# Re-pacing the residual reload and last-gain load, the early top-k turns, and the final value-table matmuls

A Trainium2 kernel in raw Bass, reviewed for correctness before it was run.

## The reference

~~~python
import jax
import jax.numpy as jnp
from jax import lax
import numpy as np
D_MODEL = 2048
BATCH = 1
SEQ = 256
DEPTH = 2
MIX_WIDTH = D_MODEL
MLSTM_WIDTH = MIX_WIDTH // 2
MLSTM_HEADS = 4
MLSTM_DV = MLSTM_WIDTH // MLSTM_HEADS
MLSTM_DK = MLSTM_DV // 2
MLSTM_CHUNK = 64
POOL_WIDTH = MIX_WIDTH - MLSTM_WIDTH
POOL_WINDOWS = (2, 4, 8, 16)
POOL_GROUP = POOL_WIDTH // len(POOL_WINDOWS)
EVEN_SIZES = (MLSTM_HEADS * MLSTM_DK, MLSTM_HEADS * MLSTM_DK, MLSTM_WIDTH, MLSTM_WIDTH, MLSTM_HEADS, MLSTM_HEADS, POOL_WIDTH)
EVEN_IN = sum(EVEN_SIZES)
GLA_HEADS = 4
GLA_DK_TOTAL = D_MODEL // 2
GLA_DV_TOTAL = D_MODEL
GLA_DK = GLA_DK_TOTAL // GLA_HEADS
GLA_DV = GLA_DV_TOTAL // GLA_HEADS
GLA_GATE_RANK = 16
GLA_TAU = 16.0
GLA_CHUNK = 32
ODD_SIZES = (GLA_DK_TOTAL, GLA_DK_TOTAL, GLA_DV_TOTAL, GLA_DV_TOTAL, GLA_GATE_RANK)
ODD_IN = sum(ODD_SIZES)
PEER_KEYS = 128
PEER_EXPERTS = PEER_KEYS * PEER_KEYS
PEER_HEADS = 8
PEER_QDIM = 256
PEER_HALF = PEER_QDIM // 2
PEER_TOPK = 16
PEER_BLOCK = 128
N_EVEN = (DEPTH + 1) // 2
N_ODD = DEPTH // 2
EPS = 1e-6
kernel_name = 'hybrid_mlstm_pool_gla_peer'
def _split(z, sizes):
    return jnp.split(z, np.cumsum(sizes)[:-1].tolist(), axis=-1)
def rmsnorm(x, g):
    xf = x.astype(jnp.float32)
    y = xf * lax.rsqrt(jnp.mean(xf * xf, axis=-1, keepdims=True) + EPS)
    return (y * g.astype(jnp.float32)).astype(x.dtype)
def headnorm(x, g):
    H, d = x.shape[-2:]
    y = x * lax.rsqrt(jnp.mean(x * x, axis=-1, keepdims=True) + EPS)
    return y * g.astype(jnp.float32).reshape(H, d)
def _to_chunks(a, L):
    nc = a.shape[2] // L
    a = a.reshape(a.shape[:2] + (nc, L) + a.shape[3:])
    return jnp.moveaxis(a, 2, 0)
def _from_chunks(a):
    a = jnp.moveaxis(a, 0, 2)
    return a.reshape(a.shape[:2] + (a.shape[2] * a.shape[3],) + a.shape[4:])
def mlstm_chunkwise(q, k, v, i_pre, f_pre):
    f32 = jnp.float32
    B, H, S, DK = q.shape
    DV = v.shape[-1]
    L = MLSTM_CHUNK
    q = q.astype(f32)
    k = k.astype(f32) * (DK ** -0.5)
    v = v.astype(f32)
    ig = i_pre.astype(f32)
    lf = jax.nn.log_sigmoid(f_pre.astype(f32))
    causal = jnp.tril(jnp.ones((L, L), dtype=bool))
    def step(carry, inp):
        C, n, m = carry
        q_, k_, v_, i_, f_ = inp
        b = jnp.cumsum(f_, axis=-1)
        dmat = jnp.where(causal, b[..., :, None] - b[..., None, :] + i_[..., None, :], -jnp.inf)
        inter = b + m[..., None]
        m_t = jnp.maximum(jnp.max(dmat, axis=-1), inter)
        a_inter = jnp.exp(inter - m_t)
        s = jnp.einsum('bhtd,bhsd->bhts', q_, k_) * jnp.exp(dmat - m_t[..., None])
        num = jnp.einsum('bhts,bhsv->bhtv', s, v_) + a_inter[..., None] * jnp.einsum('bhvd,bhtd->bhtv', C, q_)
        den = jnp.sum(s, axis=-1) + a_inter * jnp.einsum('bhd,bhtd->bht', n, q_)
        h = num / jnp.maximum(jnp.abs(den), jnp.exp(-m_t))[..., None]
        bL = b[..., -1]
        dec = bL[..., None] - b + i_
        m_new = jnp.maximum(bL + m, jnp.max(dec, axis=-1))
        wk = jnp.exp(dec - m_new[..., None])
        sc = jnp.exp(bL + m - m_new)
        C_new = sc[..., None, None] * C + jnp.einsum('bhs,bhsv,bhsd->bhvd', wk, v_, k_)
        n_new = sc[..., None] * n + jnp.einsum('bhs,bhsd->bhd', wk, k_)
        return (C_new, n_new, m_new), h
    init = (jnp.zeros((B, H, DV, DK), f32), jnp.zeros((B, H, DK), f32), jnp.zeros((B, H), f32))
    xs = (_to_chunks(q, L), _to_chunks(k, L), _to_chunks(v, L), _to_chunks(ig, L), _to_chunks(lf, L))
    _, h = lax.scan(step, init, xs)
    return _from_chunks(h)
def multiscale_pool(p, w_pool, pool_scale):
    f32 = jnp.float32
    S = p.shape[1]
    pf = p.astype(f32)
    cs = jnp.pad(jnp.cumsum(pf, axis=1), ((0, 0), (1, 0), (0, 0)))
    t = jnp.arange(S)
    outs = []
    for g, w in enumerate(POOL_WINDOWS):
        sl = slice(g * POOL_GROUP, (g + 1) * POOL_GROUP)
        c = cs[..., sl]
        lo = jnp.maximum(t + 1 - w, 0)
        cnt = jnp.minimum(t + 1, w).astype(f32)
        mixed = (c[:, 1:] - c[:, lo]) / cnt[:, None] - pf[..., sl]
        outs.append(jnp.einsum('bsc,cd->bsd', mixed, w_pool[g].astype(f32)))
    y = jnp.concatenate(outs, axis=-1) * pool_scale.astype(f32)
    return y.astype(p.dtype)
def gla_chunkwise(q, k, v, log_a):
    f32 = jnp.float32
    B, H, S, DK = q.shape
    DV = v.shape[-1]
    L = GLA_CHUNK
    q = q.astype(f32) * (DK ** -0.5)
    k = k.astype(f32)
    v = v.astype(f32)
    la = log_a.astype(f32)
    causal = jnp.tril(jnp.ones((L, L), dtype=bool))
    def step(St, inp):
        q_, k_, v_, a_ = inp
        b = jnp.cumsum(a_, axis=-2)
        rel = jnp.where(causal[..., None], b[..., :, None, :] - b[..., None, :, :], -jnp.inf)
        att = jnp.einsum('bhtd,bhsd,bhtsd->bhts', q_, k_, jnp.exp(rel))
        o = jnp.einsum('bhts,bhsv->bhtv', att, v_) + jnp.einsum('bhtd,bhdv->bhtv', q_ * jnp.exp(b), St)
        bL = b[..., -1:, :]
        S_new = jnp.exp(bL[..., 0, :])[..., None] * St + jnp.einsum('bhsd,bhsv->bhdv', k_ * jnp.exp(bL - b), v_)
        return S_new, o
    xs = (_to_chunks(q, L), _to_chunks(k, L), _to_chunks(v, L), _to_chunks(la, L))
    _, o = lax.scan(step, jnp.zeros((B, H, DK, DV), f32), xs)
    return _from_chunks(o)
def even_mixer(h, w_in, b_igate, b_fgate, head_gain, w_pool, pool_scale, w_out):
    B, S, _ = h.shape
    H = MLSTM_HEADS
    z = h @ w_in
    q, k, v, o, ig, fg, p = _split(z, EVEN_SIZES)
    def heads(a, d):
        return a.reshape(B, S, H, d).transpose(0, 2, 1, 3)
    hm = mlstm_chunkwise(heads(q, MLSTM_DK), heads(k, MLSTM_DK), heads(v, MLSTM_DV),
                         (ig + b_igate).transpose(0, 2, 1), (fg + b_fgate).transpose(0, 2, 1))
    hm = headnorm(hm.transpose(0, 2, 1, 3), head_gain).reshape(B, S, MLSTM_WIDTH)
    hm = hm * jax.nn.sigmoid(o.astype(jnp.float32))
    hp = multiscale_pool(p, w_pool, pool_scale)
    y = jnp.concatenate([hm.astype(h.dtype), hp], axis=-1)
    return y @ w_out
def odd_mixer(h, w_in, w_gate, b_gate, head_gain, w_out):
    B, S, _ = h.shape
    H = GLA_HEADS
    z = h @ w_in
    q, k, v, r, gl = _split(z, ODD_SIZES)
    log_a = jax.nn.log_sigmoid((gl @ w_gate + b_gate).astype(jnp.float32)) / GLA_TAU
    def heads(a, d):
        return a.reshape(B, S, H, d).transpose(0, 2, 1, 3)
    o = gla_chunkwise(heads(q, GLA_DK), heads(k, GLA_DK), heads(v, GLA_DV), heads(log_a, GLA_DK))
    o = headnorm(o.transpose(0, 2, 1, 3), head_gain).reshape(B, S, GLA_DV_TOTAL)
    y = (o * jax.nn.silu(r.astype(jnp.float32))).astype(h.dtype)
    return y @ w_out
def peer_ffn(h, w_q, sub_keys, u_tab, v_tab):
    f32 = jnp.float32
    B, S, D = h.shape
    hb = h.reshape((B * S) // PEER_BLOCK, PEER_BLOCK, D)
    keys = sub_keys.astype(f32)
    def block(xb):
        T = xb.shape[0]
        q = (xb @ w_q).reshape(T, PEER_HEADS, 2, PEER_HALF).astype(f32)
        s = jnp.einsum('thpc,hpnc->thpn', q, keys)
        sv, si = lax.top_k(s, PEER_TOPK)
        cand = (sv[:, :, 0, :, None] + sv[:, :, 1, None, :]).reshape(T, PEER_HEADS, PEER_TOPK * PEER_TOPK)
        cv, ci = lax.top_k(cand, PEER_TOPK)
        e1 = jnp.take_along_axis(si[:, :, 0], ci // PEER_TOPK, axis=-1)
        e2 = jnp.take_along_axis(si[:, :, 1], ci % PEER_TOPK, axis=-1)
        eid = e1 * PEER_KEYS + e2
        g = jax.nn.softmax(cv, axis=-1)
        u = jnp.take(u_tab, eid, axis=0)
        a = jnp.einsum('td,thkd->thk', xb, u).astype(f32)
        coef = (g * jax.nn.gelu(a, approximate=False)).astype(xb.dtype)
        vv = jnp.take(v_tab, eid, axis=0)
        return jnp.einsum('thk,thkd->td', coef, vv)
    y = lax.map(block, hb)
    return y.reshape(B, S, D)
def setup_inputs(seed: int = 0) -> dict:
    key = jax.random.key(seed)
    ks = jax.random.split(key, 21)
    f32 = jnp.float32
    def nrm(k, shape, std):
        return jax.random.normal(k, shape, f32) * std
    def gain(k, shape):
        return 1.0 + 0.02 * jax.random.normal(k, shape, f32)
    return {
        'x': jax.random.normal(ks[0], (BATCH, SEQ, D_MODEL), f32),
        'e_norm': gain(ks[1], (N_EVEN, D_MODEL)),
        'e_w_in': nrm(ks[2], (N_EVEN, D_MODEL, EVEN_IN), D_MODEL ** -0.5),
        'e_b_igate': nrm(ks[3], (N_EVEN, MLSTM_HEADS), 0.1),
        'e_b_fgate': 3.0 + nrm(ks[4], (N_EVEN, MLSTM_HEADS), 0.5),
        'e_head_gain': gain(ks[5], (N_EVEN, MLSTM_WIDTH)),
        'e_w_pool': nrm(ks[6], (N_EVEN, len(POOL_WINDOWS), POOL_GROUP, POOL_GROUP), POOL_GROUP ** -0.5),
        'e_pool_scale': gain(ks[7], (N_EVEN, POOL_WIDTH)),
        'e_w_out': nrm(ks[8], (N_EVEN, MIX_WIDTH, D_MODEL), MIX_WIDTH ** -0.5),
        'o_norm': gain(ks[9], (N_ODD, D_MODEL)),
        'o_w_in': nrm(ks[10], (N_ODD, D_MODEL, ODD_IN), D_MODEL ** -0.5),
        'o_w_gate': nrm(ks[11], (N_ODD, GLA_GATE_RANK, GLA_DK_TOTAL), GLA_GATE_RANK ** -0.5),
        'o_b_gate': nrm(ks[12], (N_ODD, GLA_DK_TOTAL), 0.1),
        'o_head_gain': gain(ks[13], (N_ODD, GLA_DV_TOTAL)),
        'o_w_out': nrm(ks[14], (N_ODD, GLA_DV_TOTAL, D_MODEL), GLA_DV_TOTAL ** -0.5),
        'f_norm': gain(ks[15], (DEPTH, D_MODEL)),
        'f_w_q': nrm(ks[16], (DEPTH, D_MODEL, PEER_HEADS * PEER_QDIM), D_MODEL ** -0.5),
        'f_sub_keys': nrm(ks[17], (DEPTH, PEER_HEADS, 2, PEER_KEYS, PEER_HALF), PEER_HALF ** -0.5),
        'f_u': nrm(ks[18], (DEPTH, PEER_EXPERTS, D_MODEL), D_MODEL ** -0.5),
        'f_v': nrm(ks[19], (DEPTH, PEER_EXPERTS, D_MODEL), PEER_HEADS ** -0.5),
        'final_norm': gain(ks[20], (D_MODEL,)),
    }
def reference(x, e_norm, e_w_in, e_b_igate, e_b_fgate, e_head_gain, e_w_pool, e_pool_scale, e_w_out,
              o_norm, o_w_in, o_w_gate, o_b_gate, o_head_gain, o_w_out,
              f_norm, f_w_q, f_sub_keys, f_u, f_v, final_norm):
    for layer in range(DEPTH):
        j = layer // 2
        if layer % 2 == 0:
            x = x + even_mixer(rmsnorm(x, e_norm[j]), e_w_in[j], e_b_igate[j], e_b_fgate[j], e_head_gain[j],
                               e_w_pool[j], e_pool_scale[j], e_w_out[j])
        else:
            x = x + odd_mixer(rmsnorm(x, o_norm[j]), o_w_in[j], o_w_gate[j], o_b_gate[j], o_head_gain[j], o_w_out[j])
        x = x + peer_ffn(rmsnorm(x, f_norm[layer]), f_w_q[layer], f_sub_keys[layer], f_u[layer], f_v[layer])
    return rmsnorm(x, final_norm)
_drawn_inputs = setup_inputs
def setup_inputs(seed=0):
    import zlib
    import numpy as np
    out = dict(_drawn_inputs(seed))
    spreads = {}
    factors = {'e_b_igate': 200.0, 'o_head_gain': 28.488, 'final_norm': 23.652}
    for name, (base, spread) in spreads.items():
        noise = np.random.default_rng([zlib.crc32(name.encode()), seed]).standard_normal(out[name].shape)
        drawn = base * np.exp(spread * noise) if base else spread * noise
        out[name] = jnp.asarray(drawn.astype(out[name].dtype))
    for name, factor in factors.items():
        out[name] = (out[name] * factor).astype(out[name].dtype)
    return out
~~~

## The kernel before

This version passed the check below.

Parts that the change does not touch are left out, as marked.

~~~python
from contextlib import ExitStack
import concourse.bass as bass
import numpy as np
from concourse import mybir
F32 = mybir.dt.float32
F32R = mybir.dt.float32r
BF16 = mybir.dt.bfloat16
U32 = mybir.dt.uint32
ALU = mybir.AluOpType
ACT = mybir.ActivationFunctionType
AX = mybir.AxisListType
P = 128
D = 2048
T = 256
TB = T // P
KB = D // P
EPS = 1e-6
M_HEADS, M_DK, M_DV = 4, 128, 256
M_WIDTH = M_HEADS * M_DV
POOL_WINDOWS = (2, 4, 8, 16)
POOL_GROUP = 256
G_HEADS, G_DK, G_DV = 4, 256, 512
G_RANK = 16
G_TAU = 16.0
G_SUB = 16
N_KEYS = 128
HEADS = 8
TOPK = 16
ITEMS = TB * HEADS
DIRECT = N_KEYS // 2
SC_TOKENS = 16
SC_TURNS = T // SC_TOKENS
WPARTS = 3
PIECES = 8
PIECE = KB * T // PIECES
SC_FIRST = DIRECT // 4
V_TURN = 8
SLAB = 1024
RING = 4
HELD = 3
NEG = -1e30
PHASES = [("qk", 0, 16), ("v", 0, 16), ("p", 0, 16), ("o", 0, 16), ("out", 0, 32), ("wq", 0, 32),
          ("u", 0, 256), ("vt", 0, 256),
          ("qk", 1, 32), ("r", 1, 32), ("v", 1, 32), ("out", 1, 32), ("wq", 1, 32),
          ("u", 1, 256), ("vt", 1, 256)]
SLAB0, _n = {}, 0
for _name, _layer, _k in PHASES:
    SLAB0[_name, _layer] = _n
    _n += _k
BLOCK0, _n = {}, 0
for _name, _layer, _k in PHASES:
    BLOCK0[_name, _layer] = _n
    if _name == "u":
        _n += DIRECT
    elif _name not in ("v", "vt", "out"):
        _n += _k // 2
DENSE = [sum(k for n, l, k in PHASES if l == layer and n not in ("u", "vt")) for layer in range(2)]
XT, HT = 0, 4096
E_Q, E_K, E_V, E_SO = 8192, 9216, 10240, 12288
E_PAD, E_PW = 16, 16 + T
E_PT, E_S2, E_S4 = 14336, 16512, 18688
E_PE, E_MASK, E_WPOOL, E_ICNT, E_WG = 20864, 22400, 22912, 24960, 25984
E_ROWS, E_SEL = 26560, 28352
O_Q, O_K, O_V, O_R, O_B, O_KE, O_QE, O_ATT = 8192, 10240, 12288, 16384, 20480, 22528, 26624, 28672
O_KX, O_QX = O_KE + 2048, O_KE + 3072
O_WGATE, O_WGL, O_GLT = 26624, 27648, 27904
F_GAIN, F_SCALED, F_OUT = 8192, 10240, 12288
K_QS, K_TK, K_SC, K_KEYS = 20480, 20992, 24576, 30720
def decoder_kernel(nc, x_in, dense0, dense1, u0, u1, v_tab, keys, gains, last_gain, gates_in, w_pool, inv_count,
                   w_glow, w_gate, out):
    ctx = ExitStack()
    with ctx:
        def sb(name, shape, dt=F32):
            return ctx.enter_context(nc.sbuf_tensor(name, shape, dt))
        def S(name):
            return ctx.enter_context(nc.semaphore(name))
        spill = nc.dram_tensor("x_spill", (P, TB * D), F32).ap()
# ... lines 78 to 109 left out
        ps = ctx.enter_context(nc.psum_tensor("ps", [P, 8, 512], F32))
# ... lines 111 to 198 left out
        SCORES_AT, OUTPUTS_AT = (0, 1, 3, 5), (2, 4, 6, 7)
        V_BANKS = ((0, 1), (2, 7))
        O_BANK = 3
        def o_sum(h):
            return ps[:, 5 + h % 2, 0:T]
        GLA_AT = 1
        KE_BUFS = 4
        def ke_buf(g):
            return at(O_V + 1024 * (g % KE_BUFS), 1024, 8)
        G_PER = P // G_SUB
# ... lines 209 to 217 left out
        G_NORM = [0, 16, 32, 48]
        G_EH, G_PS, G_OH, G_BG = 64, 72, 80, 96
        N_CONSTS = 5
        POOL_CONSTS = 18
        IDENT_CONSTS = 4
        WG_W = 36
        BY_HALF = [(tb, c) for tb in range(TB) for c in range(4)]
        BY_GROUP = [(tb, c) for c in range(4) for tb in range(TB)]
        BY_BANK = [(tb, c) for c in range(2) for tb in range(TB)] + [(tb, c) for tb in range(TB) for c in (2, 3)]
        ROWS = {0: BY_HALF, 1: BY_GROUP, 2: BY_BANK, 3: BY_GROUP, 4: BY_BANK}
        FIRST_DONE = {k: max(n for n in range(8) if ROWS[k][n][0] == 0) + 1 for k in range(5)}
        OUT_BANKS = {0: ((2, 7), (0, 3)), 1: ((0, 1), (2, 7))}
# ... lines 230 to 236 left out
        CHUNKS = KB // 2
        FILL = {("h", 0): 0, ("y", 0): 1, ("k", 0): 2, ("h", 1): 3, ("y", 1): 4, ("k", 1): 5}
        block = ctx.enter_context(nc.Block())
        @block.sync
        def _(sp):
            for c in range(4):
                sp.dma_start(at(XT + 1024 * c, 1024), x_in[:, c // 2, 1024 * (c % 2):1024 * (c % 2 + 1)]).then_inc(s_x[c], 16)
            sp.dma_start(gain[:, :], gains).then_inc(s_gain, 16)
            def load(slot, n, src, wait=True):
                if wait:
                    sp.wait_ge(s_used, n - (RING - 1))
                sp.dma_start(w_raw[:, slot, :], src).then_inc(s_landed[slot], 16)
            for layer, (dense, u) in enumerate(((dense0, u0), (dense1, u1))):
# ... lines 250 to 278 left out
        def _(pool):
# ... lines 280 to 321 left out
            pool.wait_ge(s_g, 4)
            pool.memset(credit[:, :], 0.0).then_inc(s_sc, 1)
            pool.wait_ge(s_sc, 1)
            pool.memset(credit[:, :], 0.0).then_inc(s_sc_ps, 1)
            def whole(fill):
# ... lines 327 to 350 left out
                pool.tensor_tensor(at(O_QE, 2048).rearrange("p (g t) -> p g t", t=G_SUB), b3,
                                   b3[:, :, mid:mid + 1].broadcast_to([P, 128, G_SUB]), ALU.subtract).then_inc(s_karg, 1)
                for g in range(T // G_SUB):
                    s0, n = g // G_PER * P, G_SUB * (g % G_PER + 1)
                    ref = G_SUB * g + mid
                    if g == 2:
                        for o, t in ((O_QX, P), (O_KX, 0)):
                            pool.tensor_tensor(at(o, 1024, 8), b8[:, :, t:t + P],
                                               b8[:, :, P - 1:P].broadcast_to([P, 8, P]), ALU.subtract).then_inc(s_karg, 1)
                    if g >= KE_BUFS:
                        pool.wait_ge(s_att_ps, att_count(g - KE_BUFS))
                    pool.tensor_tensor(ke_buf(g)[:, :, 0:n], b8[:, :, s0:s0 + n],
                                       b8[:, :, ref:ref + 1].broadcast_to([P, 8, n]), ALU.subtract).then_inc(s_karg, 1)
            for layer in range(2):
                if layer == 1:
                    whole(FILL["h", 1])
                    exponents()
                pool.wait_ge(s_xadd, rows_added(2 * layer + 1, 8))
                for c in range(PIECES):
                    pool.wait_ge(s_used, SLAB0["wq", layer] + 3 * c + 1)
                    pool.dma_start(spill[:, PIECE * c:PIECE * (c + 1)], at(XT + PIECE * c, PIECE)).then_inc(s_spill, 16)
                pool.wait_ge(s_spill, 16 * PIECES * (layer + 1))
                pool.wait_ge(s_slots, layer + 1)
                pool.memset(at(DIRECT * T, (N_KEYS - DIRECT) * T), 1.0).then_inc(s_ones, 1)
                for c in range(PIECES):
                    pool.wait_ge(s_used, SLAB0["vt", layer] + 2 * KB + RING + 4 * c)
                    pool.dma_start(at(XT + PIECE * c, PIECE), spill[:, PIECE * c:PIECE * (c + 1)]).then_inc(s_reload, 16)
                if layer == 1:
                    pool.wait_ge(s_used, SLAB0["vt", 1] + N_KEYS + RING)
                    pool.dma_start(at(F_GAIN, D), last_gain).then_inc(s_last_gain, 16)
                if layer == 0:
                    pool.wait_ge(s_used, SLAB0["qk", 1])
                    pool.dma_start(at(O_WGL, 256), w_glow).then_inc(s_consts, 16)
                    pool.dma_start(big[0:G_RANK, O_WGATE:O_WGATE + 1024], w_gate).then_inc(s_consts, 16)
                    pool.dma_start(at(K_KEYS, 2048), keys[1]).then_inc(s_keys, 16)
        @block.scalar
        def _(act):
            pending = [None]
            count = [0]
            def chain(ins):
                ins.then_inc(s_act, 1)
                count[0] += 1
                act.wait_ge(s_act, count[0])
            def hi(slot, n):
                act.wait_ge(s_landed[slot], (n // RING + 1) * 16 if isinstance(n, int) else (n - slot) * 4 + 16)
                act.activation(w_hi[:, slot, :], w_raw[:, slot, :], ACT.Copy).then_inc(s_hi, 1)
            def flush():
                if pending[0]:
                    pending[0]()
                    pending[0] = None
            def ahead(n0):
                hi(0, n0)
                hi(1, n0 + 1)
                flush()
                hi(2, n0 + 2)
                hi(3, n0 + 3)
            def stream(name, layer, nblocks, evac, after=None):
# ... lines 408 to 411 left out
                def turn(i):
# ... lines 413 to 420 left out
                    if after:
                        after(i * 2 - 1)
                with act.Fori(1, nblocks // 2) as i:
                    turn(i)
                def last():
# ... lines 426 to 430 left out
            def block_to(name, layer, o, func=ACT.Copy, width=T, skip=0, scale=1.0, hi_part=None):
                n0 = SLAB0[name, layer]
                turnwise = [0]
                def evac(b):
# ... lines 435 to 437 left out
                    else:
                        par = 1 - turnwise[0] % 2
                        turnwise[0] += 1
                        dst = big[:, bass.ds(b * width + (o + skip), T)]
                    act.wait_ge(s_used, b * 2 + (n0 + 2))
                    act.activation(dst, bank(par, T), func, scale=scale).then_inc(s_evac, 1)
                return evac
            def v_groups(layer, ngroups, o, row):
                n0 = SLAB0["v", layer]
                for g in range(ngroups):
# ... lines 448 to 455 left out
                    def evac(g=g):
                        act.wait_ge(s_used, n0 + 8 * g + 8)
                        for tb in range(TB):
                            act.activation(at(o + row * tb + 512 * g, 512), bank(3 + 2 * (g % 2) + tb),
# ... lines 460 to 507 left out
            def even():
# ... lines 509 to 554 left out
                act.wait_ge(s_pool_out, 8)
                act.wait_ge(s_used, SLAB0["out", 0] - 1)
                for c in range(CHUNKS // 2):
                    chunk_hi(c)
# ... lines 559 to 564 left out
            def odd():
# ... lines 566 to 605 left out
                def v_evac(g):
                    act.wait_ge(s_used, SLAB0["v", 1] + 8 * g + 8)
                    for tb in range(TB):
                        act.activation(at(O_V + 2048 * tb + 512 * g, 512), bank(V_BANKS[g % 2][tb]),
# ... lines 610 to 615 left out
                for g in range(G_HEADS):
                    for q in range(8):
                        if g and q == 0:
                            v_evac(g - 1)
                        if g == G_HEADS - 1 and q == 6:
                            act.wait_ge(s_used, SLAB0["out", 1] - 2)
                            for c in range(6):
                                act.wait_ge(s_y, M_HEADS + c + 1)
# ... lines 624 to 640 left out
            def experts(layer):
# ... lines 642 to 645 left out
                def q_evac(b):
                    if isinstance(b, int):
                        par = b % 2
                    else:
                        par = 1 - q_turn[0] % 2
                        q_turn[0] += 1
                    act.wait_ge(s_used, b * 2 + (qbase + 2))
                    if not (isinstance(b, int) and b < 2 and layer == 0):
                        act.wait_ge(s_sc_ps, b + 16 * layer)
                    act.activation(at(K_QS + T * par, T), bank(par, T), ACT.Copy).then_inc(s_evac, 1)
                s_turn = [0]
                def sc_save(q):
                    if isinstance(q, int):
# ... lines 659 to 661 left out
                        act.wait_ge(s_sc_ps, 16 * layer + q + 2)
                        act.activation(sc[:, :, head, par, :], bank(2 + par, T, TB), ACT.Copy).then_inc(s_sc, 1)
                    else:
                        par = s_turn[0] % 2
# ... lines 666 to 668 left out
                        dst = src.rearrange("p (a n) -> p a n", n=P)[:, 0:17:16, :]
                        act.activation(dst, bank(2 + par, T, TB), ACT.Copy).then_inc(s_sc, 1)
                stream("wq", layer, 16, q_evac, after=sc_save)
                ahead(SLAB0["u", layer])
                ubase = SLAB0["u", layer]
                def ge(b, par, first=False):
                    act.wait_ge(s_used, b * 2 + (ubase + 2))
                    dst = at(b * T, T) if isinstance(b, int) else big[:, bass.ds(b * T, T)]
                    act.activation(dst, bank(par, T), ACT.Gelu).then_inc(s_evac, 1)
                act.wait_ge(s_spill, 16 * PIECES * (layer + 1))
                ge(0, 0)
                for s in range(4):
# ... lines 681 to 693 left out
                def inside(b, par):
                    act.wait_ge(s_used, b * 2 + (ubase + 2))
                    act.activation(bank(par, T), bank(par, T), ACT.Gelu).then_inc(s_gelu, 1)
                def mix_turn(i):
# ... lines 698 to 714 left out
                act.wait_ge(s_g, SC_TURNS * 4 * (layer + 1) + 4)
                act.wait_ge(s_used, vbase - 1)
                c_hi(0, 0)
                c_hi(1, 1)
# ... lines 719 to 747 left out
        def _(dve):
            count = [0]
            def chain(ins):
                ins.then_inc(s_vec, 1)
                count[0] = count[0] + 1
                dve.wait_ge(s_vec, count[0])
            def lo(slot, n):
                dve.wait_ge(s_hi, n + 1)
                dve.tensor_tensor(w_lo[:, slot, :], w_raw[:, slot, :], w_hi[:, slot, :].bitcast(F32),
                                  ALU.subtract).then_inc(s_lo, 1)
            def ahead(n0):
                for s in range(RING):
# ... lines 760 to 771 left out
            def residual(layer):
                n0 = SLAB0["out", layer]
                for s in range(RING, 32):
                    lo(s % RING, n0 + s)
                    if s % 8 == 3:
                        g = s // 8 - 1
                        dve.wait_ge(s_used, n0 + 8 * g + 8)
                        for tb in range(TB):
                            dve.tensor_tensor(xs(tb, g), xs(tb, g), bank(OUT_BANKS[layer][g % 2][tb]),
                                              ALU.add).then_inc(s_xadd, 1)
                k = 2 * layer + 1
                for tb in range(TB):
                    if tb == 0:
                        dve.wait_ge(s_ypart, 4 * layer + 1)
                    else:
                        dve.wait_ge(s_used, n0 + 32)
                    dve.tensor_tensor(xs(tb, 3), xs(tb, 3), bank(OUT_BANKS[layer][1][tb]), ALU.add).then_inc(s_xadd, 1)
                    deviation(k, tb)
# ... lines 790 to 902 left out
            def odd():
# ... lines 904 to 978 left out
                for g in range(G_HEADS):
                    for q in range(8):
# ... lines 981 to 983 left out
                        if g == 0 and q == 0:
                            causal()
                        if g and q in (4, 5):
                            head(g - 1, q - 4)
                        n = SLAB0["v", 1] + 8 * g + q + 4
                        lo(n % RING, n)
                head(G_HEADS - 1, 0)
                head(G_HEADS - 1, 1)
# ... lines 992 to 1037 left out
                    pick.rearrange("p (c k j) -> p c k j", c=2, j=TOPK),
                    pick.rearrange("p (c k j) -> p c k j", c=2, j=TOPK),
                    sif.rearrange("p (c j) -> p c j", c=2).unsqueeze(2).broadcast_to([P, 2, TOPK, TOPK]), ALU.mult))
                if isinstance(i, int):
                    de, dc = e12[:, :, i, :], cv[:, i, :]
                else:
                    de = e12[:, :, bass.ds(i, 1), :].rearrange("p c a k -> p c (a k)")
                    dc = cv[:, bass.ds(i, 1), :].rearrange("p a k -> p (a k)")
                yield lambda: tk_chain(dve.tensor_reduce(de, pick.rearrange("p (c k j) -> p c k j", c=2, j=TOPK), AX.X, ALU.add))
                yield lambda: tk_chain(dve.tensor_copy(dc, tv))
            def experts(layer):
                norm(2 * layer + 1, FILL["k", layer], SLAB0["wq", layer])
                ubase = SLAB0["u", layer]
                def topk_turn(item, n0, slabs):
                    steps = list(topk_steps(item))
                    dve.sem_clear(s_tk)
                    tk_count[0] = 0
                    per = -(-len(steps) // len(slabs))
                    for s in slabs:
                        lo(s % 4, n0 + s)
                        for _ in range(per):
                            if steps:
                                steps.pop(0)()
                qbase = SLAB0["wq", layer]
                with dve.Fori(1, 6) as i:
                    for s in range(RING):
                        lo(s, i * RING + (qbase + s))
                dve.wait_ge(s_sc, 16 * layer + 3)
                topk_turn(0, qbase + 24, range(8))
                ahead(ubase)
                dve.wait_ge(s_sc, 16 * (layer + 1) + 1)
                topk_turn(1, ubase, range(4, 8))
                with dve.Fori(1, ITEMS - 1) as i:
                    topk_turn(i + 1, i * 8 + ubase, range(8))
                chain(dve.tensor_copy(csum[:, :], cv[:, :, 0:1].rearrange("p i k -> p (i k)")))
                dve.tensor_tensor(cv[:, :, :], cv[:, :, :], csum[:, :].unsqueeze(2).broadcast_to([P, ITEMS, TOPK]),
                                  ALU.subtract).then_inc(s_cvs, 1)
                lo(0, ubase + 8 * (SC_FIRST - 1))
                lo(1, ubase + 8 * (SC_FIRST - 1) + 1)
                dve.wait_ge(s_cexp, layer + 1)
                chain(dve.tensor_reduce(csum[:, :], cv[:, :, :], AX.X, ALU.add))
                chain(dve.reciprocal(csum[:, :], csum[:, :]))
                dve.tensor_tensor(cv[:, :, :], cv[:, :, :], csum[:, :].unsqueeze(2).broadcast_to([P, ITEMS, TOPK]),
                                  ALU.mult).then_inc(s_slots, 1)
                for s in range(2, 8):
                    lo(s % 4, ubase + 8 * (SC_FIRST - 1) + s)
                dve.wait_ge(s_jt_ps, layer + 1)
                dve.tensor_copy(jt[:, :, :].rearrange("p c t -> p (c t)"), bank(3))
                chain(dve.tensor_copy(rstd[:, :], bank(4, T)))
                pairs = rstd[:, :].rearrange("p (t x) -> p t x", x=2)
                for c in range(WPARTS):
                    chain(dve.tensor_copy(jw[:, :, c, :], pairs))
                    if c < WPARTS - 1:
                        chain(dve.tensor_tensor(pairs, pairs, jw[:, :, c, :], ALU.subtract))
                done = SC_TURNS * layer
                mixed0, spread0 = (N_KEYS - DIRECT) * layer, SC_TURNS * 4 * layer + 4
                def spread(i, k, mixed):
                    if not (isinstance(mixed, int) and mixed == mixed0):
                        dve.wait_ge(s_mix, mixed)
                    dve.wait_ge(s_hot_free, i * 8 + (done * 8 + 2 * (k + 1) + 2))
# ... lines 1098 to 1121 left out
                def scatter_turn(i):
                    for s in range(8):
                        if s % 2:
                            b = i * 4 + (SC_FIRST * 4 + (s - 5) // 2)
                            if not (isinstance(b, int) and b < DIRECT):
                                mix(b, (s - 5) // 2 % 2, i * 4 + (spread0 - 2 + (s + 1) // 2))
                        lo(s % 4, i * 8 + (ubase + 8 * SC_FIRST + s))
                        if s in (4, 6):
                            spread(i, (s - 4) // 2, i * 4 + (mixed0 - 2 + s // 2))
                        elif s in (0, 2) and not isinstance(i, int):
                            spread(i - 1, s // 2 + 2, i * 4 + (mixed0 - 2 + s // 2))
                        one_hots(i, s)
                dve.wait_ge(s_evac, BLOCK0["u", layer] + DIRECT)
                dve.wait_ge(s_ones, layer + 1)
                scatter_turn(0)
                with dve.Fori(1, SC_TURNS) as i:
                    scatter_turn(i)
                vbase = SLAB0["vt", layer]
                m0 = N_KEYS * layer
                def c_lo(block_, m, buf):
# ... lines 1142 to 1144 left out
                                      ALU.subtract).then_inc(s_clo, 1)
                mix(N_KEYS - 2, 0, spread0 + SC_TURNS * 4 - 2)
                lo(0, vbase)
                spread(SC_TURNS - 1, 2, mixed0 + N_KEYS - DIRECT - 1)
                lo(1, vbase + 1)
                spread(SC_TURNS - 1, 3, mixed0 + N_KEYS - DIRECT - 1)
                c_lo(0, m0, 0)
                c_lo(1, m0 + 1, 1)
                mix(N_KEYS - 1, 1, spread0 + SC_TURNS * 4)
                lo(2, vbase + 2)
                lo(3, vbase + 3)
                def v_blocks(i, blocks):
                    for q in blocks:
                        lo(2 * q % 4, i * 2 * V_TURN + (vbase + 2 * q))
                        c_lo(i * V_TURN + q, i * V_TURN + (m0 + q), q)
                        lo(2 * q % 4 + 1, i * 2 * V_TURN + (vbase + 2 * q + 1))
                v_blocks(0, range(2, V_TURN))
                with dve.Fori(1, N_KEYS // V_TURN - 1) as i:
                    v_blocks(i, range(V_TURN))
                v_blocks(N_KEYS // V_TURN - 1, range(V_TURN - 4))
                for s in range(8):
                    lo(s % 4, vbase + 2 * N_KEYS - 8 + s)
                    if s < 4:
                        c_lo(N_KEYS - 4 + s, m0 + N_KEYS - 4 + s, V_TURN - 4 + s)
                dve.wait_ge(s_reload, 16 * PIECES * (layer + 1))
                k = 2 * layer + 2
                def add(n):
                    tb, c = BY_BANK[n]
                    if c < 2:
                        dve.wait_ge(s_used, vbase + 2 * N_KEYS - RING)
                    elif n < 7:
                        dve.wait_ge(s_ypart, 4 * layer + 1 + (n - 4) + 1)
                    else:
                        dve.wait_ge(s_used, vbase + 2 * N_KEYS)
                    dve.tensor_tensor(xs(tb, c), xs(tb, c), bank(2 * c + tb),
                                      ALU.add).then_inc(s_xadd, 1)
                for n in range(4):
                    add(n)
                if layer == 1:
                    dve.wait_ge(s_last_gain, 16)
                    dve.wait_ge(s_xadd, rows_added(k, 4))
                    for c in range(2):
                        dve.tensor_tensor(at(F_SCALED + 512 * c, 512), xs(1, c), at(F_GAIN + 512 * c, 512),
                                          ALU.mult).then_inc(s_scaled, 1)
                for n in range(4, 6):
                    add(n)
                deviation(k, 0)
                def finished(tb, c):
                    dve.scalar_tensor_tensor(out=at(F_OUT + D * tb + 512 * c, 512), in0=xs(tb, c),
                                             scalar=rroot[:, tb:tb + 1], in1=at(F_GAIN + 512 * c, 512),
                                             op0=ALU.mult, op1=ALU.mult).then_inc(s_fin, 1)
                if layer == 1:
                    dve.wait_ge(s_diag, TB * k + 1)
                    finished(0, 0)
                    finished(0, 1)
                add(6)
                add(7)
                if layer == 1:
                    finished(0, 2)
                    finished(0, 3)
                deviation(k, 1)
                if layer == 1:
                    dve.wait_ge(s_diag, TB * k + 2)
                    finished(1, 2)
# ... lines 1209 to 1214 left out
        def _(pe):
# ... lines 1216 to 1219 left out
            def half_block(slot, n, b, half, fill=None):
                pe.wait_ge(s_lo, n + 1)
                for k in range(8):
                    kb = 8 * half + k
                    if fill is not None:
                        pe.wait_ge(s_alo, KB * fill + max(kb, 3) + 1)
                    c = slice(P * k, P * (k + 1))
                    ins = three(ps[:, b, 0:T], w_hi[:, slot, c], w_lo[:, slot, c], act_hi_t[:, kb, :],
                                act_lo_t[:, kb, :], start=kb == 0, stop=kb == KB - 1)
                ins.then_inc(s_used, 1)
            def gemm(name, layer, nblocks, fill=None, between=None, strict=False):
                n0, b0 = SLAB0[name, layer], BLOCK0[name, layer]
                def blk(i, par, first=False):
                    if first and strict:
                        pe.wait_ge(s_evac, b0)
                    elif not (isinstance(i, int) and b0 + 2 * i + par < 2):
                        pe.wait_ge(s_evac, i * 2 + (b0 + par - 1))
                    for half in range(2):
                        s = 2 * par + half
                        half_block(s, i * 4 + (n0 + s), par, half, fill if first and par == 0 else None)
                blk(0, 0, True)
                blk(0, 1, True)
                if between:
                    between(0)
                with pe.Fori(1, nblocks // 2) as i:
                    blk(i, 0)
                    if between:
# ... lines 1247 to 1252 left out
            def v_groups(layer, ngroups):
                n0 = SLAB0["v", layer]
                for g in range(ngroups):
                    if g >= 2:
                        pe.wait_ge(s_vevac, 4 * layer + 2 * (g - 1))
                    for q in range(8):
                        pe.wait_ge(s_lo, n0 + 8 * g + q + 1)
                        for k in range(2):
                            kb = 2 * q + k
                            c = slice(512 * k, 512 * (k + 1))
                            for tb in range(TB):
# ... lines 1264 to 1267 left out
                                ins = pe.matmul(out, act_hi_t[:, kb, t], w_hi[:, q % 4, c], start=False,
                                                stop=kb == KB - 1)
                        ins.then_inc(s_used, 1)
            def turn(k):
                for tb in range(TB):
                    pe.wait_ge(s_diag, TB * k + tb + 1)
                    for j in range(KB):
                        pe.matmul(ps[:, j // 4 * 2 + tb, P * (j % 4):P * (j % 4 + 1)],
                                  at(XT + D * tb + P * j, P), diag[:, tb, :], start=True, stop=True).then_inc(s_turned, 1)
            def out_gemm(layer, beside):
                n0 = SLAB0["out", layer]
                def piece(g, q, tb):
                    for k in range(2):
                        kb = 2 * q + k
# ... lines 1282 to 1290 left out
                for g in range(4):
                    if g >= 2:
                        pe.wait_ge(s_xadd, rows_added(2 * layer + 1, 2 * (g - 1)))
                    for q in range(8 if g < 3 else 8 - HELD):
                        pe.wait_ge(s_lo, n0 + 8 * g + q + 1)
                        piece(g, q, 0)
                        piece(g, q, 1).then_inc(s_used, 1)
                        if g == 0 and q in beside:
                            beside[q]()
                for q in range(8 - HELD, 8):
                    pe.wait_ge(s_lo, n0 + 24 + q + 1)
                    ins = piece(3, q, 0)
                ins.then_inc(s_ypart, 1)
                for q in range(8 - HELD, 8):
                    piece(3, q, 1).then_inc(s_used, 1)
                turn(2 * layer + 1)
            def even():
# ... lines 1308 to 1383 left out
            def odd():
# ... lines 1385 to 1461 left out
                for g in range(G_HEADS):
                    if g >= 2:
                        pe.wait_ge(s_vevac, 4 + 2 * (g - 1))
                    for q in range(8):
                        pe.wait_ge(s_lo, v0 + 8 * g + q + 1)
                        for k in range(2):
                            kb = 2 * q + k
                            c = slice(512 * k, 512 * (k + 1))
                            for tb in range(TB):
# ... lines 1471 to 1474 left out
                                ins = pe.matmul(out, act_hi_t[:, kb, t], w_hi[:, q % 4, c], start=False,
                                                stop=kb == KB - 1)
                        ins.then_inc(s_used, 1)
                        if g and q == 1:
                            o_head(g - 1)
# ... lines 1480 to 1482 left out
            def experts(layer):
                pe.wait_ge(s_keys, 16 * (layer + 1))
                def key_scores(q, par=None):
                    par = q % 2 if par is None else par
                    pe.wait_ge(s_evac, q + (BLOCK0["wq", layer] + 1))
                    if not (isinstance(q, int) and q < 2):
                        pe.wait_ge(s_sc, q + 16 * layer)
                    rhs = at(K_KEYS + P * q, P) if isinstance(q, int) else big[:, bass.ds(q * P + K_KEYS, P)]
                    for tb in range(TB):
# ... lines 1492 to 1504 left out
                def scatter_turn(i):
                    for b in range(4):
                        if isinstance(i, int) and b < 2:
                            pe.wait_ge(s_evac, ub + DIRECT + b - 1)
                        else:
# ... lines 1510 to 1528 left out
                def scatter(i, s):
# ... lines 1530 to 1539 left out
                    ins.then_inc(s_hot_free, 1)
                with pe.Fori(0, SC_FIRST - 1) as i:
                    u_turn(i)
                u_turn(SC_FIRST - 1, slots)
                scatter_turn(0)
                with pe.Fori(1, SC_TURNS) as i:
                    scatter_turn(i)
                v0, m0 = SLAB0["vt", layer], N_KEYS * layer
                def v_piece(s, half, buf, tb, n, first=False):
                    t, c = slice(P * tb, P * (tb + 1)), slice(512 * n, 512 * (n + 1))
                    o = bank(4 * half + 2 * n + tb)
                    pe.matmul(o, act_lo_t[:, buf, t], w_hi[:, s % 4, c], start=first, stop=False, skip_group_check=True)
# ... lines 1552 to 1554 left out
                def v_blocks(i, blocks):
                    for q in blocks:
                        pe.wait_ge(s_clo, i * V_TURN + (m0 + q + 1))
                        first = isinstance(i, int) and i == 0 and q == 0
                        for half in range(2):
                            s = 2 * q + half
                            pe.wait_ge(s_lo, i * 2 * V_TURN + (v0 + s + 1))
                            if first and half:
                                pe.wait_ge(s_g, SC_TURNS * 4 * (layer + 1) + 4)
                            for n in (1, 0):
                                for tb in range(TB):
                                    if first and not half and n == 0:
                                        pe.wait_ge(s_mix, (N_KEYS - DIRECT) * (layer + 1) - 1 + tb)
                                    ins = v_piece(s, half, q, tb, n, first)
                            ins.then_inc(s_used, 1)
                v_blocks(0, range(V_TURN))
                with pe.Fori(1, N_KEYS // V_TURN - 1) as i:
                    v_blocks(i, range(V_TURN))
                v_blocks(N_KEYS // V_TURN - 1, range(V_TURN - 4))
                for s in range(8 - HELD):
                    if s < 4:
                        pe.wait_ge(s_clo, m0 + N_KEYS - 4 + s + 1)
                    pe.wait_ge(s_lo, v0 + 2 * N_KEYS - 8 + s + 1)
                    for tb in range(TB):
                        for n in range(2):
                            ins = v_piece(s, s // 4, V_TURN - 4 + s % 4, tb, n)
                    ins.then_inc(s_used, 1)
                for tb in range(TB):
                    for n in range(2):
                        for s in range(8 - HELD, 8):
                            if tb == 0 and n == 0:
                                pe.wait_ge(s_lo, v0 + 2 * N_KEYS - 8 + s + 1)
                            ins = v_piece(s, 1, V_TURN - 4 + s % 4, tb, n)
                            if tb == 1 and n == 1:
                                ins.then_inc(s_used, 1)
                        if tb == 0 or n == 0:
                            ins.then_inc(s_ypart, 1)
                if layer == 0:
                    turn(2)
            even()
            experts(0)
            odd()
            experts(1)
INPUTS = ["x_in", "dense0", "dense1", "u0", "u1", "v_tab", "keys", "gains", "last_gain", "gates_in", "w_pool", "inv_count",
          "w_glow", "w_gate"]
def lay_out(x, e_norm, e_w_in, e_b_igate, e_b_fgate, e_head_gain, e_w_pool, e_pool_scale, e_w_out,
            o_norm, o_w_in, o_w_gate, o_b_gate, o_head_gain, o_w_out,
            f_norm, f_w_q, f_sub_keys, f_u, f_v, final_norm):
    def blocks(w):
        n = w.shape[1] // P
        return w.reshape(2, 8, P, n, P).transpose(3, 0, 2, 1, 4).reshape(2 * n, P, SLAB)
    def groups(w):
        n = w.shape[1] // 512
        return w.reshape(8, 2, P, n, 512).transpose(3, 0, 2, 1, 4).reshape(8 * n, P, SLAB)
    def table(u):
        return u.reshape(N_KEYS, P, 2, 8, P).transpose(0, 2, 4, 3, 1).reshape(2 * N_KEYS, P, SLAB)
    def column(g):
        return g.reshape(-1, P).T
    a = np.ascontiguousarray
    we, wo = e_w_in[0], o_w_in[0]
    dense0 = np.concatenate([blocks(we[:, 0:1024]), groups(we[:, 1024:2048]), blocks(we[:, 3080:4104]),
                             blocks(we[:, 2048:3072]), groups(np.concatenate([e_w_out[0][M_WIDTH:], e_w_out[0][:M_WIDTH]])),
# ... lines 1617 to 1627 left out
    return {
        "x_in": a(x[0].reshape(TB, P, D).transpose(1, 0, 2)),
        "dense0": a(dense0), "dense1": a(dense1), "u0": a(table(f_u[0])), "u1": a(table(f_u[1])),
        "v_tab": a(f_v), "keys": a(f_sub_keys.transpose(0, 4, 1, 2, 3).reshape(2, P, 2048)),
        "gains": a(gains), "last_gain": a(np.broadcast_to(final_norm.reshape(1, D), (P, D))), "gates_in": gates,
        "w_pool": a(e_w_pool[0].reshape(4, 2, P, POOL_GROUP).transpose(2, 0, 1, 3).reshape(P, 2048)),
        "inv_count": a(np.broadcast_to(inv.reshape(1, 1024), (P, 1024))),
# ... lines 1635 to 1637 left out
def kernel(**inputs):
    import concourse.bacc as bacc
    from concourse.bass_utils import run_bass_kernel_spmd as run
    arrays = lay_out(**{k: np.asarray(v) for k, v in inputs.items()})
    nc = bacc.Bacc("TRN2", target_bir_lowering=False, num_devices=1)
    args = [nc.dram_tensor(f"in_{n}", arrays[n].shape, F32, kind="ExternalInput").ap() for n in INPUTS]
    out = nc.dram_tensor("out_0", (P, TB, D), F32, kind="ExternalOutput").ap()
# ... lines 1645 to 1649 left out
~~~

## The change

The residual's reload from DRAM and the load of the last gain are cut into smaller pieces and spread over more of the value-table stream, so that they compete less with the weight slabs. The top-k of item 1 moves from the start of the expert-table stream into the query projection, behind item 0, so that both run beside slabs 16 to 31 of that stream. At the end of the value table, PE works on each held slab as it lands, for three of the four output banks, and leaves the fourth bank to a last pass. The adds into the residual can then still overlap the last matmuls.

~~~diff
--- before.py
+++ after.py
@@ -32,8 +32,12 @@
 SC_TURNS = T // SC_TOKENS
 WPARTS = 3
 PIECES = 8
 PIECE = KB * T // PIECES
+BACK = 16
+BACK_PIECE = KB * T // BACK
+GAIN_PIECES = 8
+GAIN_FROM = 5
 SC_FIRST = DIRECT // 4
 V_TURN = 8
 SLAB = 1024
 RING = 4
@@ -371,14 +375,18 @@
                     pool.dma_start(spill[:, PIECE * c:PIECE * (c + 1)], at(XT + PIECE * c, PIECE)).then_inc(s_spill, 16)
                 pool.wait_ge(s_spill, 16 * PIECES * (layer + 1))
                 pool.wait_ge(s_slots, layer + 1)
                 pool.memset(at(DIRECT * T, (N_KEYS - DIRECT) * T), 1.0).then_inc(s_ones, 1)
-                for c in range(PIECES):
-                    pool.wait_ge(s_used, SLAB0["vt", layer] + 2 * KB + RING + 4 * c)
-                    pool.dma_start(at(XT + PIECE * c, PIECE), spill[:, PIECE * c:PIECE * (c + 1)]).then_inc(s_reload, 16)
-                if layer == 1:
-                    pool.wait_ge(s_used, SLAB0["vt", 1] + N_KEYS + RING)
-                    pool.dma_start(at(F_GAIN, D), last_gain).then_inc(s_last_gain, 16)
+                for c in range(BACK):
+                    n = SLAB0["vt", layer] + 2 * KB + RING + 12 * c
+                    piece = slice(BACK_PIECE * c, BACK_PIECE * (c + 1))
+                    pool.wait_ge(s_used, n)
+                    pool.dma_start(at(XT + BACK_PIECE * c, BACK_PIECE), spill[:, piece]).then_inc(s_reload, 16)
+                    g = c - GAIN_FROM
+                    if layer == 1 and 0 <= g < GAIN_PIECES:
+                        w = D // GAIN_PIECES
+                        pool.wait_ge(s_used, n + 6)
+                        pool.dma_start(at(F_GAIN + w * g, w), last_gain[:, w * g:w * (g + 1)]).then_inc(s_last_gain, 16)
                 if layer == 0:
                     pool.wait_ge(s_used, SLAB0["qk", 1])
                     pool.dma_start(at(O_WGL, 256), w_glow).then_inc(s_consts, 16)
                     pool.dma_start(big[0:G_RANK, O_WGATE:O_WGATE + 1024], w_gate).then_inc(s_consts, 16)
@@ -1058,16 +1066,18 @@
                         for _ in range(per):
                             if steps:
                                 steps.pop(0)()
                 qbase = SLAB0["wq", layer]
-                with dve.Fori(1, 6) as i:
+                with dve.Fori(1, 4) as i:
                     for s in range(RING):
                         lo(s, i * RING + (qbase + s))
-                dve.wait_ge(s_sc, 16 * layer + 3)
-                topk_turn(0, qbase + 24, range(8))
+                for item in range(2):
+                    dve.wait_ge(s_sc, 16 * layer + 2 * item + 3)
+                    topk_turn(item, qbase + 16 + 8 * item, range(8))
                 ahead(ubase)
                 dve.wait_ge(s_sc, 16 * (layer + 1) + 1)
-                topk_turn(1, ubase, range(4, 8))
+                for s in range(RING):
+                    lo(s, ubase + RING + s)
                 with dve.Fori(1, ITEMS - 1) as i:
                     topk_turn(i + 1, i * 8 + ubase, range(8))
                 chain(dve.tensor_copy(csum[:, :], cv[:, :, 0:1].rearrange("p i k -> p (i k)")))
                 dve.tensor_tensor(cv[:, :, :], cv[:, :, :], csum[:, :].unsqueeze(2).broadcast_to([P, ITEMS, TOPK]),
@@ -1165,9 +1175,9 @@
                 for s in range(8):
                     lo(s % 4, vbase + 2 * N_KEYS - 8 + s)
                     if s < 4:
                         c_lo(N_KEYS - 4 + s, m0 + N_KEYS - 4 + s, V_TURN - 4 + s)
-                dve.wait_ge(s_reload, 16 * PIECES * (layer + 1))
+                dve.wait_ge(s_reload, 16 * BACK * (layer + 1))
                 k = 2 * layer + 2
                 def add(n):
                     tb, c = BY_BANK[n]
                     if c < 2:
@@ -1180,9 +1190,9 @@
                                       ALU.add).then_inc(s_xadd, 1)
                 for n in range(4):
                     add(n)
                 if layer == 1:
-                    dve.wait_ge(s_last_gain, 16)
+                    dve.wait_ge(s_last_gain, 16 * GAIN_PIECES)
                     dve.wait_ge(s_xadd, rows_added(k, 4))
                     for c in range(2):
                         dve.tensor_tensor(at(F_SCALED + 512 * c, 512), xs(1, c), at(F_GAIN + 512 * c, 512),
                                           ALU.mult).then_inc(s_scaled, 1)
@@ -1578,18 +1588,16 @@
                     for tb in range(TB):
                         for n in range(2):
                             ins = v_piece(s, s // 4, V_TURN - 4 + s % 4, tb, n)
                     ins.then_inc(s_used, 1)
-                for tb in range(TB):
-                    for n in range(2):
-                        for s in range(8 - HELD, 8):
-                            if tb == 0 and n == 0:
-                                pe.wait_ge(s_lo, v0 + 2 * N_KEYS - 8 + s + 1)
-                            ins = v_piece(s, 1, V_TURN - 4 + s % 4, tb, n)
-                            if tb == 1 and n == 1:
-                                ins.then_inc(s_used, 1)
-                        if tb == 0 or n == 0:
+                for s in range(8 - HELD, 8):
+                    pe.wait_ge(s_lo, v0 + 2 * N_KEYS - 8 + s + 1)
+                    for tb, n in ((0, 0), (0, 1), (1, 0)):
+                        ins = v_piece(s, 1, V_TURN - 4 + s % 4, tb, n)
+                        if s == 7:
                             ins.then_inc(s_ypart, 1)
+                for s in range(8 - HELD, 8):
+                    v_piece(s, 1, V_TURN - 4 + s % 4, 1, 1).then_inc(s_used, 1)
                 if layer == 0:
                     turn(2)
             even()
             experts(0)
~~~

## The check

The check is the build for the chip, then a run in the instruction-level simulator with its race detector on. The run must end, and the outputs must be finite and agree with the reference within bounds. The ways it can end:

A. it passes
B. a data race: two accesses to the same memory (SBUF, PSUM or DRAM) that nothing orders, a PSUM bank conflict among them
C. a semaphore race: a wait that different increments can meet, or an increment or clear that is not ordered with a wait and can change what the wait sees
D. deadlock or hang: instructions wait on each other for ever, whether the build finds the cycle, the simulator stops, or the run times out
E. NaN or inf turns up in an output or on the way
F. wrong values: finite, but they differ from the reference by more than the check allows
G. a read of memory that was never written or still holds another tile's data, or an access out of bounds
H. the build refuses the kernel: no space, an operand or instruction that the hardware rules do not allow, or a check of the builder such as low-precision accumulation
I. the chip stops the program with an error

## The review, before the run

**Reload into XT.** The pieces are `BACK_PIECE` = 16·256/16 = 256 columns, so piece c covers exactly coefficient block c. Its readers are `c_hi`, `c_lo` and, through the split copies, PE. Pool waits for `SLAB0["vt", layer] + 36 + 12c`. At c = 0, 36 used slabs mean blocks 0 to 17 are multiplied, and PE took each block only after `pe.wait_ge(s_clo, ...)`. All 16 overwritten blocks are therefore free from the first piece on. The last threshold is 36 + 180 = 216 of 256, so it is always reached. DVE waits for `s_reload` only after its last `lo` and `c_lo`, so PE can get there without it.

**Reload counts.** 16 DMAs of 16 make 256 per layer, and DVE waits for `16 * BACK * (layer + 1)`. Only full totals are waited for. This matters because pieces in flight share one semaphore, and the Trainium skill's DMA page says partial counts do not tell which bytes landed. The spill keeps `PIECES`, and its waits are unchanged. Layer 1's spill overwrites the DRAM only after `s_xadd` counts that follow layer 0's reload wait.

**Last gain.** c = 5 to 12 gives g = 0 to 7, eight pieces of 256 columns. Piece g overwrites block 32 + g at threshold 102 + 12g, when at least 51 + 6g blocks are consumed. The tightest case, g = 0, needs block 32 gone and has 51 gone. The thresholds n, n + 6, n + 12 rise, so Pool never waits out of order. The wait is `16 * GAIN_PIECES` = 128, the full total.

**Slab accounting on DVE.** `Fori(1, 4)` covers wq slabs 4 to 15. The two turns cover 16 to 23 and 24 to 31, `ahead(ubase)` takes u 0 to 3, and the new loop takes u 4 to 7. The main loop then starts at u 8 as before. No slab is missed or repeated. All phase bases are multiples of 4, so `lo(s, ubase + RING + s)` names the right slot.

**Scores for items 0 and 1.** This place deserves the least trust. `s_sc` begins at 1, and save q raises it to 16·layer + q + 2. The two-row step `0:17:16` in `sc_save` shows token-block-major storage, so item 1 is head 1 of token block 0 and needs saves 2 and 3. That is 16·layer + 5, exactly `16 * layer + 2 * item + 3`. Later saves write other heads.

**Deadlock there.** DVE has finished `lo` through slab 15 before item 0's wait and through slab 23 before item 1's wait. ACT reaches `hi` of slab 15 in its turn 3, after `after(i*2 - 1)` of turn 2 completed save 3. The item 1 wait is therefore already satisfiable without further DVE work. Items 2 and up still follow the wait for `16 * (layer + 1) + 1`.

**Top-k scratch and `s_tk`.** Two turns now run back to back with `sem_clear(s_tk)` between them, which is how trips of the existing loop already run. With `range(8)`, `per` rounds up, so no step is dropped. The scratch at `K_TK` overlays mixer data, and its last readers precede the end of the output projection that DVE already waited for in `norm`.

**Value tail on PE.** Slabs s = 5, 6, 7 still each wait for `s_lo`. Slab 255 loads once 252 are used, which s = 3 supplies, so holding back three increments cannot stop the ring. `s_ypart` rises three times at s = 7 in the order banks 4, 6, 5. `add(4)`, `add(5)` and `add(6)` read those banks at 4·layer + 2, 3 and 4. The last pass writes bank 7 only and gives the three missing `s_used` increments, which `add(7)` awaits. No bank is written by PE while DVE reads it, which the skill's PSUM page forbids. In layer 0, `turn(2)` still follows and waits for `s_diag`.

**Numerics and shapes.** Each bank adds the slabs in the same order as before. The slices of `spill` and `last_gain` tile their tensors exactly.

Chances: A 92%, B 3%, C 1%, D 2%, E 0.3%, F 0.9%, G 0.4%, H 0.3%, I 0.1%.

Forecast: A

## The result

The version passed the check. It also gave the right result on a Trainium2 chip.

## Which parts matter

Each of these was run through the same check:

- the change without its part at lines 375 to 380 (from `for c in range(PIECES):`) of the kernel before: deadlocked ("DeadlockException: Deadlock detected! / simulate(): machine quiescent with 64 timeline(s) still parked — deadlock: /   core 0 I-14456: parked on SemWait { wait: SyncWait { sync_type: semaphore, id: 116, ant_name: Some("s_used"), wait_mode: sem_ge_reg, wait_value: None, wait_reg: Some("SP_tmp_224") }, receive_overhead_ns: 0 }")
- the change without its part at lines 1062 to 1069 (from `with dve.Fori(1, 6) as i:`) of the kernel before: passed the check
- the change without its part at lines 1582 to 1592 (from `for tb in range(TB):`) of the kernel before: passed the check

## Why

**Reload into XT.** Pool writes XT over coefficient blocks 0 to 15 while PE is still working through the value table. `BACK_PIECE` is 256 columns, so piece c covers block c. Pool first waits for `SLAB0["vt", layer] + 2 * KB + RING + 12 * c`. At c = 0 that is 36 used slabs, or 18 blocks, so all sixteen overwritten blocks are finished.

The upper end matters too. At c = 15 the threshold is 36 + 180 = 216 of 256. PE reaches it without DVE's `s_reload` wait, because that wait comes after DVE's last `lo` and `c_lo` of the table. A pitch of 15 instead of 12 would give 261, a count the table alone never reaches; that was not run.

**Counts of `s_reload`.** Sixteen DMAs of 16 give 256 per layer, and DVE asks for `16 * BACK * (layer + 1)`. The run without the part at lines 375 to 380 decides this point. The old Pool loop gives 8 × 16 = 128 in layer 0, while DVE still asks for 256.

In code order, DVE's waiter stands after the last `lo` of layer 0's value table and before `add(0)`. The next increments of `s_reload` stand in Pool's layer 1 code, after `pool.wait_ge(s_xadd, rows_added(2 * layer + 1, 8))`. DVE supplies those adds only later, in layer 1's mixer. DVE waits for Pool and Pool for DVE. That run deadlocked, and its message names SP parked on `s_used`. This fits: with DVE stopped, no new `lo` lets PE release slabs. The message printed shows only one of the 64 parked timelines, so that DVE's wait in layer 0 comes first is derived from the counts.

**Last gain.** Pieces g = 0 to 7 write blocks 32 to 39 at thresholds 102 + 12g. The tightest is g = 0, with 51 blocks consumed where 33 suffice. DVE waits for the whole `16 * GAIN_PIECES`. The same omission would leave this at 16 against 128, but the first shortage comes earlier.

**Early top-k.** The new code covers query slabs 4 to 15 in `Fori(1, 4)`, 16 to 31 in the two turns, then the first eight expert slabs. The next loop starts at slab 8, as before. Item 1 needs score saves 2 and 3. The wait `16 * layer + 2 * item + 3` gives 16·layer + 5, the count after save 3. Keeping the constant 3 for both items would have left this wait short of saves 2 and 3; whether the wait on `s_hi` inside `lo`, which precedes item 1's first step, would still have ordered the read was not run. Leaving `Fori(1, 6)` in place would have split slabs 16 to 23 twice and pushed `s_lo` ahead of the data (not run).

**Value tail.** In this tail `s_ypart` rises only at `if s == 7:`, in the order (0, 0), (0, 1), (1, 0), which are banks 4, 6 and 5. `add(4)`, `add(5)` and `add(6)` read those banks at counts 4·layer + 2, 3 and 4. The last pass writes bank 7 only. `add(7)` waits for the full `s_used`. Without the `if`, slab 5 alone would have raised the count three times, and DVE could have read unfinished banks that PE was still writing (not run). Withheld increments do not stop the ring: slab 255 loads at 252 used slabs, which s = 3 supplies.

**What the evidence does not settle.** The check also passed without the top-k part and without the value-tail part. Each can therefore be left out without failing this check, and neither run tells how close its thresholds are to failing. No run separates the two DVE waits from the Pool loop in the other direction. No timings are shown, so any gain in speed is open.

## On a chip

The version gave the right result on a Trainium2 chip, but how many chip runs were made is not shown. The DMA page of the Trainium skill says that when transfers in flight share one semaphore, an intermediate count does not tell which bytes landed; the printed code waits only for the full totals of `s_reload` and `s_last_gain`. The skill's PSUM page says two engines on one bank and quadrant collide without arbitration, and here the code's `s_ypart` counts (banks 4, 6 and 5) and `s_used` counts (the others) keep DVE off the banks that PE is still writing.

## The review in hindsight

The forecast was right. The step that decided it was setting increments against waits with numbers: "16 DMAs of 16 make 256 per layer, and DVE waits for `16 * BACK * (layer + 1)`". The run with the old Pool loop, where the counts are 128 against 256, deadlocked, so the Pool loop and the DVE waits are coupled.

The thresholds were also followed to both ends: 36 at the first piece for safety, 216 of 256 at the last for reachability. The `s_ypart` order was matched to the banks of `add(4)` to `add(6)`.

The place said to deserve the least trust, the scores for items 0 and 1, was sound. It was also independent, since the check passes with the old order as well.

One statement was firmer than its support: that ACT "reaches `hi` of slab 15 in its turn 3" depends on the body of `turn` in `stream`, which is mostly left out. The passing run bears out the conclusion that nothing hangs there.

## What to carry to other kernels

When a transfer is cut into more pieces, recount the semaphore total on the producing side and every wait on the consuming side; in the run that kept the old loop with the new wait, the kernel deadlocked, and the timeline named in the message was parked on another semaphore. Check a paced schedule piece by piece: each threshold must leave the data that its piece overwrites already read, and the last must be reachable without anything that comes after the consumer's own wait. Where several transfers in flight share one semaphore, check that no wait relies on less than their full total, since a smaller count does not tell which bytes have landed.
